# A change to a kernel

A Trainium2 kernel in raw Bass. Each change is traced through the code before it is run; then its result is given, and at the end why.

## The inputs

From the reference program:

~~~python
D_MODEL = 1024
BATCH = 1
SEQ = 512
DEPTH = 1
D_MIX = D_MODEL
D_ATT = D_MIX // 2
D_HYENA = D_MIX - D_ATT
DIFF_HEAD_DIM = 64
V_HEAD_DIM = 2 * DIFF_HEAD_DIM
N_DIFF_HEADS = D_ATT // V_HEAD_DIM
N_HYENA_GROUPS = 8
HYENA_GROUP_DIM = D_HYENA // N_HYENA_GROUPS
D_IN = 3 * D_ATT + 3 * D_HYENA
HYENA_SHORT_CONV = 3
HYENA_EMB_DIM = 33
HYENA_FILTER_ORDER = 64
HYENA_DECAY_TARGET = 1e-2
HYENA_FAST_DECAY = 0.3
HYENA_SLOW_DECAY = 1.5
D_FF = 2816
REL_BUCKETS = 32
REL_MAX_DIST = 128
Q_BLOCK = 128
RMS_EPS = 1e-6
kernel_name = "hymba_diffattn_hyena_macaron_encoder"
F32 = jnp.float32
_drawn_inputs = setup_inputs
def setup_inputs(seed: int = 0) -> dict:
    key = jax.random.key(seed)
    ks = iter(jax.random.split(key, 48))
    def nrm(shape, scale):
        return jax.random.normal(next(ks), shape, F32) * scale
    def gain(shape):
        return 1.0 + nrm(shape, 0.02)
    D, L, FO, E = D_MODEL, DEPTH, HYENA_FILTER_ORDER, HYENA_EMB_DIM
    return {
        "x": nrm((BATCH, SEQ, D), 1.0),
        "rel_bias": nrm((REL_BUCKETS, N_DIFF_HEADS), 0.2),
        "ffn1_norm": gain((L, D)),
        "ffn1_w_gate": nrm((L, D, D_FF), D ** -0.5),
        "ffn1_w_up": nrm((L, D, D_FF), D ** -0.5),
        "ffn1_w_down": nrm((L, D_FF, D), D_FF ** -0.5),
        "mix_norm": gain((L, D)),
        "w_in": nrm((L, D, D_IN), D ** -0.5),
        "lambda_q1": nrm((L, DIFF_HEAD_DIM), 0.1),
        "lambda_k1": nrm((L, DIFF_HEAD_DIM), 0.1),
        "lambda_q2": nrm((L, DIFF_HEAD_DIM), 0.1),
        "lambda_k2": nrm((L, DIFF_HEAD_DIM), 0.1),
        "diff_subln": gain((L, V_HEAD_DIM)),
        "hy_conv_w": nrm((L, HYENA_SHORT_CONV, 3 * D_HYENA), HYENA_SHORT_CONV ** -0.5),
        "hy_conv_b": nrm((L, 3 * D_HYENA), 0.02),
        "hy_f_w1": nrm((L, E, FO), E ** -0.5),
        "hy_f_b1": nrm((L, FO), 0.02),
        "hy_f_w2": nrm((L, FO, FO), FO ** -0.5),
        "hy_f_b2": nrm((L, FO), 0.02),
        "hy_f_w3": nrm((L, FO, FO), FO ** -0.5),
        "hy_f_b3": nrm((L, FO), 0.02),
        "hy_f_w4": nrm((L, FO, 2 * D_HYENA), FO ** -0.5),
        "hy_f_freq": gain((L, FO)),
        "hy_bias": nrm((L, D_HYENA), 1.0),
        "hy_out_norm": gain((L, D_HYENA)),
        "w_out": nrm((L, D_MIX, D), D_MIX ** -0.5),
        "ffn2_norm": gain((L, D)),
        "ffn2_w_gate": nrm((L, D, D_FF), D ** -0.5),
        "ffn2_w_up": nrm((L, D, D_FF), D ** -0.5),
        "ffn2_w_down": nrm((L, D_FF, D), D_FF ** -0.5),
        "final_norm": gain((D,)),
    }
def setup_inputs(seed=0):
    import zlib
    import numpy as np
    out = dict(_drawn_inputs(seed))
    spreads = {}
    factors = {'ffn1_norm': 4.617,
     'lambda_k1': 8.0,
     'lambda_q2': 8.0,
     'diff_subln': 7.276,
     'hy_conv_b': 2.856,
     'hy_f_b1': 3.487,
     'hy_f_b2': 3.319,
     'hy_f_b3': 2.706,
     'hy_f_freq': 5.004,
     'hy_out_norm': 5.692,
     'ffn2_norm': 8.0,
     'final_norm': 2.777}
    for name, (base, spread) in spreads.items():
        noise = np.random.default_rng([zlib.crc32(name.encode()), seed]).standard_normal(out[name].shape)
        drawn = base * np.exp(spread * noise) if base else spread * noise
        out[name] = __import__('jax').numpy.asarray(drawn.astype(out[name].dtype))
    for name, factor in factors.items():
        out[name] = (out[name] * factor).astype(out[name].dtype)
    return out
~~~

## The kernel

This version passes the check below. Parts that the changes do not touch are left out, as marked.

~~~python
from contextlib import ExitStack
import math
import numpy as np
import concourse.bass as bass
from concourse import mybir
F32 = mybir.dt.float32
F32R = mybir.dt.float32r
ALU = mybir.AluOpType
ACT = mybir.ActivationFunctionType
AX = mybir.AxisListType
P = 128
D = 1024
S = 512
FF = 2816
KD = D // P
NF = FF // P
NT = S // P
HEADS = 4
DK = 64
# ... lines 20 to 29 left out
RAW = 4
SPLIT = 2
# ... lines 32 to 35 left out
N_OUT = N_MIX + 6 * HEADS
N_FF2 = N_OUT + KD
# ... lines 38 to 44 stand in the diff
SEQ += [(m, h) for h in range(HEADS) for m in ((0, 1, 2, 3) if h < 3 else (0, 1, 3, 2))]
TILE_OF = {mg: n for n, mg in enumerate(SEQ)}
TAPPED = [n for n, (m, g) in enumerate(SEQ) if m >= 3]
FQ = S // 2
FORWARD_BANKS = (4, 5, 6, 7)
INV_BANKS = (4, 5, 1, 4)
# ... lines 51 to 56 left out
COLS = {}
# ... lines 58 to 67 left out
def build(nc, a, out):
    ctx = ExitStack()
    with ctx:
        def sem(name):
            return ctx.enter_context(nc.semaphore(name))
# ... lines 73 to 75 left out
        def place(name, shape, dt=F32, at=None):
            size = 4 * int(np.prod(shape[1:]))
            if at is None:
                line = LINE if size >= 512 else 32
                at = base + (top[0] - base + line - 1) // line * line
                top[0] = at + size
            t = nc.alloc_sbuf_tensor_at(name, shape, dt, offset=at)
            return t, at
        resid, resid_at = place("resid", [P, KD, S])
        x_hi, x_hi_at = place("x_hi", [P, KD, S], F32R)
        x_lo, x_lo_at = place("x_lo", [P, KD, S], F32R)
        raw, _ = place("raw", [P, RAW, 8, P])
        w_hi, _ = place("w_hi", [P, SPLIT, 8, P], F32R)
        w_lo, _ = place("w_lo", [P, SPLIT, 8, P], F32R)
        ident, _ = place("ident", [P, P])
        ones, _ = place("ones", [P, P])
        halves, _ = place("halves", [P, P])
        cols, _ = place("cols", [P, NCOLS])
        eps, _ = place("eps", [P, 1])
        rinv, _ = place("rinv", [P, S])
        ssq, _ = place("ssq", [P, S])
        lam_in, lam_in_at = place("lam_in", [P, 4, DK])
        lam, _ = place("lam", [P, 8])
        mix_r, _ = place("mix_r", [P, 48])
        soft, _ = place("soft", [P, 8])
        x_r, _ = place("x_r", [P, 16])
        k_hi, k_hi_at = place("k_hi", [P, S], F32R)
        cos_t, _ = place("cos_t", [P, NT, FQ])
        sin_t, _ = place("sin_t", [P, NT, FQ])
        cos_u, _ = place("cos_u", [P, 2, FQ])
        sin_u, _ = place("sin_u", [P, 2, FQ])
        cos_i, _ = place("cos_i", [P, 2, FQ + 1])
        sin_i, _ = place("sin_i", [P, 2, FQ])
# ... lines 109 to 111 left out
        mlp_k, _ = place("mlp_k", [P, S])
        _, vec_at = place("vec_room", [P, 2, S])
        hid_at = top[0]
        h_hi, _ = place("h_hi", [P, NF, S], F32R)
        h_lo, _ = place("h_lo", [P, NF, S], F32R)
# ... lines 117 to 122 left out
        bias, bias_at = place("bias", [P, 2, bias_w])
        q_t, q_t_at = place("q_t", [P, S])
        k_t, k_t_at = place("k_t", [P, S])
        v_t, _ = place("v_t", [P, S])
        v_nat, _ = place("v_nat", [P, NT, P])
# ... lines 128 to 130 left out
        zpad, _ = place("zpad", [P, 3, 520])
        x0c, _ = place("x0c", [P, NG, S])
        vx, _ = place("vx", [P, NG, S])
        vx_nat, vx_nat_at = place("vx_nat", [P, NT, S])
        q_hi, _ = place("q_hi", [P, S], F32R)
        assert top[0] <= end
        q_lo, _ = place("q_lo", [P, S], F32R, at=q_t_at)
        k_lo, _ = place("k_lo", [P, S], F32R, at=k_t_at)
        sq, _ = place("sq", [P, 2, S], at=silu_at)
        logit, _ = place("logit", [P, 2, S], at=silu_at)
        prob, _ = place("prob", [P, 2, S], at=tmp2_at)
        conv, _ = place("conv", [P, 2, S], at=vec_at)
        vec, _ = place("vec", [HEADS, 2 * S], at=vec_at)
        decay, _ = place("decay", [P, NT, S], at=attn_at)
        w4, _ = place("w4", [P, D_HY], at=att_o_at)
        w4_back, _ = place("w4_back", [P, D_HY], at=att_o_at + 4 * S)
        bias_row, _ = place("bias_row", [1, D_HY], at=att_o_at + 8 * S)
        end_u, _ = place("end_u", [1, FQ], at=att_o_at + 12 * S)
        ksig, _ = place("ksig", [P, 4, S], at=attn_t_at)
        kern_p, _ = place("kern_p", [P, NT, S], at=resid_at)
        kern_q, _ = place("kern_q", [P, NT, S], at=resid_at + 4 * NT * S)
        sig0, _ = place("sig0", [P, 4, S], at=hsum_at)
        sig1, _ = place("sig1", [P, 4, S], at=vx_nat_at)
        prod, _ = place("prod", [P, 4, S], at=hdiff_at)
# ... lines 155 to 161 stand in the diff
        w2, _ = place("w2", [FO, FO], at=lam_in_at + 4 * FO)
        w3, _ = place("w3", [FO, 2 * FO], at=lam_in_at + 8 * FO)
        rel, _ = place("rel", [BUCKETS, HEADS], at=late_at + 4 * (4 * S + FO))
        onehot, _ = place("onehot", [BUCKETS, 2 * S], at=late_at + 4 * 5 * S)
        ma_hi, _ = place("ma_hi", [P, HEADS, S], F32R, at=q_t_at)
        ma_lo, _ = place("ma_lo", [P, HEADS, S], F32R, at=tmp2_at)
        mh_hi, _ = place("mh_hi", [P, NG, S], F32R, at=hdiff_at)
        mh_lo, _ = place("mh_lo", [P, NG, S], F32R, at=vx_nat_at)
        x_fin, _ = place("x_fin", [P, KD, S], at=x_lo_at)
        o_nat, _ = place("o_nat", [P, NT, D], at=x_hi_at)
        rcol, _ = place("rcol", [P, 8], at=silu_at)
        bank = [ctx.enter_context(nc.psum_tensor(f"bank{i}", [P, S], F32)) for i in range(8)]
        vec_dram = nc.dram_tensor("vec_dram", [HEADS, 2 * S], F32, kind="Internal").ap()
# ... lines 175 to 191 stand in the diff
        tok_inv, tok_spread = sem("tok_inv"), sem("tok_spread")
        gate_scaled, gate_act, up_scaled, h_made, h_hi_made, h_split = (
            sem(n) for n in ("gate_scaled", "gate_act", "up_scaled", "h_made", "h_hi_made", "h_split"))
        mlp_sum, mlp_arg, mlp_act, vec_sum, vec_set = (
            sem(n) for n in ("mlp_sum", "mlp_arg", "mlp_act", "vec_sum", "vec_set"))
        lam_dot, lam_exp = sem("lam_dot"), sem("lam_exp")
        w4_set, filt_sum, filt_read, filt_set = sem("w4_set"), sem("filt_sum"), sem("filt_read"), sem("filt_set")
        resid_saved, resid_back = sem("resid_saved"), sem("resid_back")
        qk_hi_made, qk_split = sem("qk_hi_made"), sem("qk_split")
        proj_read, score_sum, logit_set, prob_set, attn_set, r0_set = (
            sem(n) for n in ("proj_read", "score_sum", "logit_set", "prob_set", "attn_set", "r0_set"))
        v_turned, v_set, attn_turned, attn_t_set, pv_sum, att_sq, att_o_set = (
            sem(n) for n in ("v_turned", "v_set", "attn_turned", "attn_t_set", "pv_sum", "att_sq", "att_o_set"))
        tap_set, vx_set, vx_turned, vx_nat_set = (
            sem(n) for n in ("tap_set", "vx_set", "vx_turned", "vx_nat_set"))
# ... lines 207 to 210 left out
        hy_sq, hy_col_sum, hy_root, hy_inv, hy_wide, hy_spread, hy_scaled, mh_hi_made, mh_split = (
            sem(n) for n in ("hy_sq", "hy_col_sum", "hy_root", "hy_inv", "hy_wide", "hy_spread", "hy_scaled",
                             "mh_hi_made", "mh_split"))
        att_col_sum, att_mean, att_root, att_inv, att_spread, att_scaled, ma_hi_made, ma_split, out_sum = (
            sem(n) for n in ("att_col_sum", "att_mean", "att_root", "att_inv", "att_spread", "att_scaled",
                             "ma_hi_made", "ma_split", "out_sum"))
        fin_set, fin_turned, col_sum, col_root, rcol_set, out_even, out_odd = (
            sem(n) for n in ("fin_set", "fin_turned", "col_sum", "col_root", "rcol_set", "out_even", "out_odd"))
        dve_chain = sem("dve_chain")
        def wait(eng, s, count):
            if not (isinstance(count, int) and count <= 0):
                eng.wait_ge(s, count)
        def number(n0, stride=0, i=0):
            return n0 + i * stride if stride else n0
        def col(name, k=0):
# ... lines 226 to 231 stand in the diff
        block = ctx.enter_context(nc.Block())
        @block.sync
        def _(sp):
            def load(src, kb, n0, stride=0, i=0):
                slot = n0 % RAW
                wait(sp, w_split, number(n0 - RAW + 1, stride, i))
                dst = raw[:, slot, 0:kb, :]
                if src.shape[1] != kb:
                    dst = dst.rearrange("p (k j) c -> p k (j c)", j=2)
                sp.dma_start(dst, src).then_inc(raw_landed[slot], 16)
            def others():
                sp.dma_start(z_t[:], a["c_z"]).then_inc(mlp_landed, 16)
                sp.dma_start(lam_in[:].rearrange("p k d -> p (k d)"), a["lambdas"].to_broadcast([P, 4 * DK])).then_inc(lam_landed, 16)
                sp.dma_start(rel[:], a["rel_bias"]).then_inc(late_landed, 16)
                sp.dma_start(onehot[:], a["c_onehot"]).then_inc(late_landed, 16)
                sp.dma_start(cos_t[:], a["c_cos"].rearrange("(t p) f -> p t f", p=P)).then_inc(dft_landed, 16)
                sp.dma_start(sin_t[:], a["c_sin"].rearrange("(t p) f -> p t f", p=P)).then_inc(dft_landed, 16)
                sp.dma_start(cos_u[:], a["c_cos_u"].rearrange("(t p) f -> p t f", p=P)).then_inc(dft_landed, 16)
                sp.dma_start(sin_u[:], a["c_sin_u"].rearrange("(t p) f -> p t f", p=P)).then_inc(dft_landed, 16)
                sp.dma_start(cos_i[:], a["c_cos_i"].rearrange("(t p) f -> p t f", p=P)).then_inc(dft_landed, 16)
                sp.dma_start(sin_i[:], a["c_sin_i"].rearrange("(t p) f -> p t f", p=P)).then_inc(dft_landed, 16)
            def mlp_weights():
                sp.wait_ge(lam_dot, 2)
                for dst, name in ((w1[:], "hy_f_w1"), (w2[:], "hy_f_w2"), (w3[:, 0:FO], "hy_f_w3"), (w3[:, FO:P], "hy_f_w3")):
                    sp.dma_start(dst, a[name][0]).then_inc(mlp_landed, 16)
            def gate_up(wg, wu, n_first):
                g, u = (w.rearrange("f p k c -> (f p) k c") for w in (wg, wu))
                def body(i):
                    for b in range(2):
# ... lines 261 to 280 stand in the diff
                    body(0)
                    body(1)
                with sp.Fori(2, NF // 2) as i:
                    body(i)
            def down(wd, n_first):
                w = wd.rearrange("d p k c -> (d p) k c")
                with sp.Fori(0, 2) as i:
# ... lines 288 to 297 stand in the diff
            mlp_weights()
            down(a["ffn1_w_down"], N_DOWN1)
            w = a["w_in"]
            for n, (m, g) in enumerate(SEQ):
                load(w[NG * m + g], KD, N_MIX + n)
                if n == 3:
                    sp.wait_ge(w_used, N_MIX)
                    sp.dma_start(decay[:], a["c_decay"].rearrange("(t p) c -> p t c", p=P)).then_inc(filt_landed, 16)
                    for half in range(2):
                        rows = slice(half * FO, (half + 1) * FO)
                        sp.dma_start(w4[rows, :], a["hy_f_w4"][0][:, 0:D_HY]).then_inc(filt_landed, 16)
                        sp.dma_start(w4_back[rows, :], a["hy_f_w4"][0][:, D_HY:]).then_inc(filt_landed, 16)
                    sp.dma_start(bias_row[:], a["hy_bias"]).then_inc(filt_landed, 16)
                    sp.dma_start(end_u[:], a["c_end_u"]).then_inc(filt_landed, 16)
# ... lines 312 to 331 left out
        def _(pool):
            nc.gpsimd.memset(ones[:], 1.0).then_inc(consts_set, 1)
            nc.gpsimd.memset(eps[:], EPS).then_inc(consts_set, 1)
# ... lines 335 to 339 left out
            def squares(s):
                wait(pool, ssq_summed, s - 1)
                pool.wait_ge(ssq_added, (KD + 1) * (s - 1) + 1)
                nc.gpsimd.memset(ssq[:], 0.0).then_inc(ssq_added, 1)
                with pool.Fori(0, KD // 2) as i:
                    for b in range(2):
# ... lines 346 to 353 stand in the diff
            pool.wait_ge(w_used, N_MIX)
            nc.gpsimd.memset(zpad[:], 0.0).then_inc(pads_set, 1)
            for h in range(HEADS):
                wait(pool, logit_set, 2 * NT * (h - 1))
                toeplitz = bass.AP(vec_dram.tensor, vec_dram.offset + h * 2 * S, [[1, P], [1, bias_w]])
                pool.dma_start(bias[:, h % 2, :], toeplitz).then_inc(bias_landed[h % 2], 16)
            squares(2)
            squares(3)
# ... lines 362 to 368 stand in the diff
                wait(act, w_used, number(n0 - SPLIT + 1, stride, i))
                nc.scalar.copy(w_hi[:, half, 0:kb, :], raw[:, slot, 0:kb, :]).then_inc(w_hi_made, 1)
            def resid_block(s, j, stride=0, i=0, middle=None):
                at = number(j, stride, i)
                def square():
                    act.wait_ge(ssq_added, number((KD + 1) * (s - 1) + j + 1, stride, i))
                    nc.scalar.activation(sq[:, j % 2, :], resid[:, at, :], ACT.Square).then_inc(resid_sq, 1)
# ... lines 376 to 378 left out
                if s < 3:
                    nc.scalar.activation(x_hi[:, at, :], resid[:, at, :], ACT.Copy,
                                         scale=cols[:, bass.ds(at + COLS[GAIN[s]], 1)]).then_inc(x_hi_made, 1)
# ... lines 382 to 384 left out
            def root(s):
                act.wait_ge(ssq_summed, s)
                nc.scalar.activation(x_r[:, 4:8], bank[7][:, 0:NT], ACT.Sqrt, bias=eps[:], scale=1.0 / D).then_inc(root_made, 1)
# ... lines 388 to 391 left out
            def gate_up(ffn, n_first, i, first=False):
                for b in range(2):
                    f0 = NF * ffn + b
                    n = n_first + 2 * b
                    early = first and b == 0
                    head = early and ffn == 0
# ... lines 398 to 415 stand in the diff
            def down(s, i, last=False, sines=False):
                for j in range(4):
# ... lines 418 to 421 left out
                            mlp_sin((4 * i + j) // 2 - 1)
                    resid_block(s, j, 4, i, middle=(lambda: split(8, N_MIX + 1)) if (s, i, j) == (1, 1, 3) else None)
# ... lines 424 to 453 stand in the diff
            with act.Fori(1, NF // 2) as i:
# ... lines 455 to 457 left out
            def exps(h, qb):
                for c in range(2):
                    n = 2 * (NT * h + qb) + c
                    act.wait_ge(logit_set, n + 1)
                    wait(act, attn_set, NT * h + qb)
                    at = 16 + 2 * (NT * h + qb) + c
                    nc.scalar.activation(prob[:, c, :], logit[:, c, :], ACT.Exp, bias=stat[:, c:c + 1],
                                         scale=-1.0, accum_out=stat[:, at:at + 1]).then_inc(prob_set, 1)
            def tap(n):
# ... lines 467 to 470 left out
                dst = x0c[:, g, :] if m == 3 else conv[:, m - 4, :]
                nc.scalar.activation(dst, zpad[:, m - 3, 1:S + 1], ACT.Identity, bias=col("conv_b", 4 * (m - 3) + g),
                                     scale=col("conv_w", 12 + 4 * (m - 3) + g)).then_inc(tap_set, 1)
# ... lines 474 to 480 left out
            def qk_high(h, m):
                hi, src = ((q_hi, q_t), (k_hi, k_t))[m]
# ... lines 483 to 514 left out
            def att_roots(part):
                h0, h1 = ATT_ROOTS[part]
                act.wait_ge(att_mean, h1)
                nc.scalar.activation(stat[:, 80 + NT * h0:80 + NT * h1], stat[:, 64 + NT * h0:64 + NT * h1], ACT.Sqrt,
                                     bias=eps[:], scale=1.0 / P).then_inc(att_root, 1)
# ... lines 520 to 643 left out
        def _(dve):
# ... lines 645 to 649 left out
            def split(kb, n0, stride=0, i=0):
                slot, half = n0 % RAW, n0 % SPLIT
                dve.wait_ge(w_hi_made, number(n0 + 1, stride, i))
                nc.vector.tensor_tensor(w_lo[:, half, 0:kb, :], raw[:, slot, 0:kb, :],
                                        w_hi[:, half, 0:kb, :].bitcast(F32), ALU.subtract).then_inc(w_split, 1)
            def resid_add(s, j, stride=0, i=0):
                at = number(j, stride, i)
                per = PER_BLOCK[s]
                if s == 2:
                    if j % 2 == 0:
                        dve.wait_ge(out_sum, j // 2 + 1)
                    else:
                        dve.wait_ge(w_used, N_OUT + OUT_TILES.index((0, j // 2)) + 1)
                    dve.wait_ge(resid_back, 16)
                    acc = bank[OUT_BANKS[j // 2][j % 2]][:]
                else:
                    dve.wait_ge(w_used, number(N_STAGE[s] + per * (j + 1), per * stride, i))
                    acc = bank[4 + j % 2][:]
                if s == 2:
                    ins = nc.vector.tensor_tensor(resid[:, at, :], resid[:, at, :], acc, ALU.add)
                else:
                    ins = nc.vector.scalar_tensor_tensor(resid[:, at, :], acc, 0.5, resid[:, at, :], ALU.mult, ALU.add)
                ins.then_inc(resid_set, 1)
            def x_low(j):
# ... lines 674 to 684 stand in the diff
            def x_rinv():
                dve.wait_ge(x_spread, 1)
                nc.vector.tensor_copy(rinv[:], bank[7][:]).then_inc(rinv_made, 1)
                dve.wait_ge(rinv_made, 1)
            def resid_split(s, j, stride=0, i=0):
                at = number(j, stride, i)
                dve.wait_ge(x_hi_made, number(KD * s + j + 1, stride, i))
                nc.vector.scalar_tensor_tensor(x_lo[:, at, :], resid[:, at, :], cols[:, bass.ds(at + COLS[GAIN[s]], 1)],
                                               x_hi[:, at, :].bitcast(F32), ALU.mult, ALU.subtract).then_inc(x_split, 1)
            def invert(s):
                dve.wait_ge(root_made, s)
                nc.vector.reciprocal(x_r[:, 8:12], x_r[:, 4:8]).then_inc(tok_inv, 1)
# ... lines 697 to 700 left out
            def mlp_argument(k):
# ... lines 702 to 711 left out
                def turns():
                    link(nc.vector.tensor_scalar(turns_of, turns_of, ROUND, None, ALU.subtract))
# ... lines 714 to 720 left out
            def gate_up(ffn, n_first, i, first=False):
                for b in range(2):
                    f0 = NF * ffn + b
                    n = n_first + 2 * b
                    early = first and b == 0
                    head = early and ffn == 0
# ... lines 727 to 735 stand in the diff
                        invert(2 * ffn)
# ... lines 737 to 743 stand in the diff
                    if early and not head:
                        split(8, n + 3, 4, i)
# ... lines 746 to 750 left out
                    nc.vector.tensor_tensor(h_lo[:, at, :], bank[2 + b][:], h_hi[:, at, :].bitcast(F32),
                                            ALU.subtract).then_inc(h_split, 1)
            def down(s, i, last=False, arguments=False):
                for j in range(4):
# ... lines 755 to 764 left out
                    else:
                        at = number(j, 4, i)
# ... lines 767 to 781 stand in the diff
                gate_up(0, N_FF1, i, first=i == 0)
            for k in range(2):
                dve.wait_ge(vec_sum, k + 1)
                nc.vector.tensor_scalar(vec[:, k * S:(k + 1) * S], bank[4 + k][0:HEADS, :], DK ** 0.5, None,
                                        ALU.mult).then_inc(vec_set, 1)
            dve.wait_ge(lam_landed, 16)
            for k in range(2):
                nc.vector.tensor_tensor_reduce(lam_in[:, 2 * k, :], lam_in[:, 2 * k, :], lam_in[:, 2 * k + 1, :], 1.0, 0.0,
                                               ALU.mult, ALU.add, lam[:, k:k + 1]).then_inc(lam_dot, 1)
# ... lines 791 to 798 left out
            def project(n):
# ... lines 800 to 802 left out
                dst = (q_t, k_t, v_t)[m][:] if m < 3 else zpad[:, m - 3, 1:S + 1]
                if m == 0:
                    src, r = (x.rearrange("p (t q) -> p t q", t=NT) for x in (src, r))
                    dst = back_to_front(dst)
                nc.vector.tensor_tensor(dst, src, r, ALU.mult).then_inc(proj_read, 1)
            def split_qk(h, m):
                dve.wait_ge(qk_hi_made, 2 * h + m + 1)
                lo, src, hi = ((q_lo, q_t, q_hi), (k_lo, k_t, k_hi))[m]
                nc.vector.tensor_tensor(lo[:], src[:], hi[:].bitcast(F32), ALU.subtract).then_inc(qk_split, 1)
            def filters(t):
# ... lines 813 to 818 left out
                else:
                    nc.vector.tensor_tensor(hsum[:, 0, :], total, decay[:, 0, :], ALU.mult).then_inc(filt_read, 1)
                    dve.wait_ge(filt_read, 1)
                    first = hsum[0:1, 0, :]
# ... lines 823 to 828 left out
            def taps(n):
                m, g = SEQ[n]
                dst = x0c[:, g, :] if m == 3 else conv[:, m - 4, :]
# ... lines 832 to 864 left out
            def kernel_spectrum(k):
# ... lines 866 to 868 left out
                dst = kern_p if k < 2 else kern_q
# ... lines 870 to 1137 left out
        def _(pe):
            def tile(dst, operand, n0, stride=0, i=0, first=True, last=True, ready=None, between=None):
                half = n0 % SPLIT
                pe.wait_ge(w_split, number(n0 + 1, stride, i))
                kb = len(operand)
                for k, (hi, lo) in enumerate(operand):
                    if ready:
                        pe.wait_ge(ready[0], ready[1] + k + 1)
                    nc.tensor.matmul(dst, w_hi[:, half, k, :], hi, start=first and k == 0, stop=False)
                    nc.tensor.matmul(dst, w_hi[:, half, k, :], lo, start=False, stop=False)
                    ins = nc.tensor.matmul(dst, w_lo[:, half, k, :], hi, start=False, stop=last and k == kb - 1)
                    if between and k in between:
                        between[k]()
                ins.then_inc(w_used, 1)
            x_ops = [(x_hi[:, k, :], x_lo[:, k, :]) for k in range(KD)]
            h_ops = [(h_hi[:, k, :], h_lo[:, k, :]) for k in range(NF)]
            def sum_squares(s):
                pe.wait_ge(ssq_added, (KD + 1) * s + 1)
                for t in range(NT):
                    ins = nc.tensor.matmul(bank[7][:, t:t + 1], ssq[:, t * P:(t + 1) * P], ones[:, 0:1], start=True, stop=True)
                ins.then_inc(ssq_summed, 1)
            def spread_tokens(s):
                pe.wait_ge(tok_inv, s)
                for t in range(NT):
                    ins = nc.tensor.transpose(bank[7][:, t * P:(t + 1) * P], x_r[:, 8 + t:9 + t].to_broadcast([P, P]), ident[:])
                ins.then_inc(tok_spread, 1)
            def gate_up(ffn, n_first, i, first=False):
                for b in range(2):
                    f0 = NF * ffn + b
                    n = n_first + 2 * b
# ... lines 1168 to 1175 stand in the diff
                    if first and b == 0:
                        sum_squares(2 * ffn)
                    wait(pe, h_split, number(f0 - 1, 2, i))
                    tile(bank[2 + b][:], x_ops, n + 1, 4, i,
                         between={KD // 2: lambda: spread_tokens(2 * ffn)} if first and b == 0 else None)
            def down(s, i, first=False, mlps=False):
                for j in range(4):
                    if mlps and 4 * i + j in (1, 3, 5):
                        mlp((4 * i + j) // 2)
                    wait(pe, resid_set, number(KD * (s - 1) + j - 1, 4, i))
                    for c, (k0, kb) in enumerate(CHUNKS):
                        tile(bank[4 + j % 2][:], h_ops[k0:k0 + kb], N_STAGE[s] + 3 * j + c, 12, i,
                             first=c == 0, last=c == 2,
                             ready=(h_split, NF * (s // 2) + k0) if first and j == 0 else None)
            def mlp(k):
                src = z_t[:] if k == 0 else act3[0:FO, :]
                if k == 0:
# ... lines 1193 to 1207 stand in the diff
                for t in range(NT):
                    ins = nc.tensor.transpose(bank[7][:, t * P:(t + 1) * P], x_r[:, 8 + t:9 + t].to_broadcast([P, P]), ident[:])
                ins.then_inc(x_spread, 1)
            pe.wait_ge(consts_set, 1)
# ... lines 1212 to 1219 stand in the diff
            for k in range(2):
                nc.tensor.matmul(bank[4 + k][0:HEADS, :], rel[:], onehot[:, k * S:(k + 1) * S],
# ... lines 1222 to 1224 left out
            pe.wait_ge(vec_set, 2)
            down(1, 0, first=True, mlps=True)
            down(1, 1, mlps=True)
            def project(n, between=None):
                wait(pe, proj_read, n - 1)
                if n == 23:
                    pe.wait_ge(long_read, 3)
                tile(bank[n % 2][:], x_ops, N_MIX + n, ready=(x_split, KD) if n == 0 else None, between=between)
            def scores(h, qb):
                for c in range(2):
                    wait(pe, logit_set, 2 * (NT * h + qb) + c - 1)
                    part, block = slice(DK * c, DK * (c + 1)), slice(qb * P, (qb + 1) * P)
# ... lines 1237 to 1277 left out
            def forward(f):
                pe.wait_ge(vx_nat_set, NG)
                wait(pe, spec_read, f)
                for k, table in enumerate((cos_u, cos_u, sin_u, sin_u)):
                    part = slice(f * P, (f + 1) * P)
# ... lines 1283 to 1330 left out
            def inverse(g):
# ... lines 1332 to 1336 left out
                dst, part = bank[INV_BANKS[g]], slice(g * P, (g + 1) * P)
# ... lines 1338 to 1370 left out
            def out_half(n, jj):
                part, pair = OUT_TILES[n]
# ... lines 1373 to 1382 left out
                hi, lo = ((ma_hi, ma_lo), (mh_hi, mh_lo))[part]
                half = n % SPLIT
                dst = bank[OUT_BANKS[pair][jj]][:]
# ... lines 1386 to 1397 left out
            def first_out(between):
# ... lines 1399 to 1401 left out
                for k in range(4):
                    pe.wait_ge(mh_split, k + 1)
                    for jj in range(2):
                        dst = bank[OUT_BANKS[0][jj]][:]
# ... lines 1406 to 1521 left out
def constants():
# ... lines 1523 to 1541 left out
    hi, lo = math.log(1e-2) / 0.3, math.log(1e-2) / 1.5
    deltas = np.linspace(lo, hi, D_HY, dtype=np.float32)
# ... lines 1544 to 1553 left out
    onehot = np.zeros((BUCKETS, 2 * S))
    onehot[bucket, np.arange(2 * S - 1)] = 1.0
# ... lines 1556 to 1562 stand in the diff
    columns = np.zeros((P, NCOLS), dtype=np.float32)
    for name, key in (("ffn1_norm", "ffn1_norm"), ("mix_norm", "mix_norm"), ("ffn2_norm", "ffn2_norm"), ("final_norm", "final_norm"),
# ... lines 1565 to 1567 left out
    for n, key in enumerate(("hy_f_b1", "hy_f_b2", "hy_f_b3", "hy_f_freq")):
        columns[:, COLS["mlp"] + n] = np.tile(get(key).reshape(FO), 2)
    lambdas = np.concatenate([get(name).reshape(1, DK) for name in ("lambda_q1", "lambda_k1", "lambda_q2", "lambda_k2")], axis=1)
    made = {"x_t": get("x")[0].T, "columns": columns, "lambdas": lambdas}
# ... lines 1572 to 1589 left out
~~~

## The check

Each version is built for the chip and then run in the instruction-level simulator with its race detector on. The run must end, and the outputs must be finite and agree with the reference within bounds. A version can fail by a data race, a semaphore race, a deadlock, NaN or inf, wrong values, a read of memory that it has not written, or a refusal by the build. The simulator fills memory that was never written with NaN and refuses most reads of bytes that still belong to an earlier tile. The race detector takes semaphore waits and drains, with what follows from them, as order. Queue order serves between TensorE's matmuls and transposes, except in the row-tile case below; on another engine it does not order a compute instruction's write after an earlier compute instruction's read, whatever the distance. It also counts as data races, when nothing orders them, two engines on one PSUM bank and 32-partition quadrant, reads included; two matmuls from different row tiles of one tiling mode into one bank and quadrant; and two Pool instructions in which different Q7 cores both read or both write the same 16 partitions, the cores being counted from each operand's start partition. A wait on an engine's compute instruction covers its earlier compute instructions. Most reads of SBUF or PSUM bytes last written under another tensor's name are refused, padding included.

## Change 1, to the kernel above

~~~diff
--- before.py
+++ after.py
@@ -38,7 +38,8 @@
 N_DOWN2 = N_FF2 + 2 * NF
 N_END = N_DOWN2 + 3 * KD
 assert all(n % RAW == 0 for n in (N_DOWN1, N_MIX, N_OUT, N_FF2, N_DOWN2, N_END))
-WARM = 10
+WARM = 16
+PIECES = ((0, 2), (2, 4), (4, 8))
 OUT_TILES = [(1, 0), (1, 1), (1, 2), (1, 3), (0, 0), (0, 1), (0, 2), (0, 3)]
 OUT_BANKS = [(0, 1), (2, 3), (4, 5), (6, 7)]
 SEQ = [(4, 0), (5, 0), (4, 1), (5, 1), (4, 2), (5, 2), (4, 3), (5, 3)]
@@ -155,7 +156,9 @@
         hy_o, _ = place("hy_o", [P, NG, S], at=hsum_at)
         squares_h, _ = place("squares_h", [P, NG, S], at=hdiff_at)
         stat, _ = place("stat", [P, 256], at=lam_in_at)
-        x_nat, _ = place("x_nat", [P, NT, D], at=hid_at)
+        sq8, _ = place("sq8", [P, KD, S], at=hid_at)
+        w_hi2, _ = place("w_hi2", [P, 2, 8, P], F32R, at=hid_at + 4 * KD * S)
+        w_lo2, _ = place("w_lo2", [P, 2, 8, P], F32R, at=hid_at + 4 * (KD * S + 2 * 8 * P))
         late_at = hid_at + 4 * (2 * NF - 7) * S
         z_t, _ = place("z_t", [EMB, S], at=k_hi_at)
         w1, _ = place("w1", [EMB, FO], at=lam_in_at)
@@ -175,17 +178,17 @@
         resid_dram = nc.dram_tensor("resid_dram", [P, KD, S], F32, kind="Internal").ap()
         raw_landed = [sem(f"raw_landed{i}") for i in range(RAW)]
         w_hi_made, w_split, w_used = sem("w_hi_made"), sem("w_split"), sem("w_used")
-        early_landed = [sem(f"early_landed{n}") for n in range(2)]
+        early_landed = [sem(f"early_landed{n}") for n in range(4)]
         early_hi, early_split = sem("early_hi"), sem("early_split")
         x_landed = [sem(f"x_landed{k}") for k in range(KD)]
-        tokens_landed = [sem(f"tokens_landed{t}") for t in range(NT)]
         ident_landed, cols_landed, mlp_landed, lam_landed, dft_landed, late_landed, filt_landed = (
             sem(n) for n in ("ident_landed", "cols_landed", "mlp_landed", "lam_landed",
                              "dft_landed", "late_landed", "filt_landed"))
         vec_stored, stored = sem("vec_stored"), sem("stored")
         bias_landed = [sem(f"bias_landed{i}") for i in range(2)]
         consts_set, halves_zero, pads_set = sem("consts_set"), sem("halves_zero"), sem("pads_set")
-        x_sq, x_root, x_inv, x_spread = (sem(n) for n in ("x_sq", "x_root", "x_inv", "x_spread"))
+        x_sq, x_added, x_summed, x_root, x_inv, x_spread = (
+            sem(n) for n in ("x_sq", "x_added", "x_summed", "x_root", "x_inv", "x_spread"))
         resid_set, resid_sq, ssq_added, x_hi_made, x_split = (
             sem(n) for n in ("resid_set", "resid_sq", "ssq_added", "x_hi_made", "x_split"))
         ssq_summed, root_made, rinv_made = sem("ssq_summed"), sem("root_made"), sem("rinv_made")
@@ -226,6 +229,10 @@
             return cols[:, COLS[name] + k:COLS[name] + k + 1]
         def back_to_front(ap):
             return bass.AP(ap.tensor, ap.offset + P - 1, [ap.ap[0], [P, NT], [-1, P]])
+        def piece(eng, w, n, part):
+            k0, k1 = PIECES[part]
+            eng.dma_start(raw[:, n, k0:k1, :], w[0:P, k0:k1, :]).then_inc(
+                raw_landed[n] if part == 2 else early_landed[2 * part + n], 16)
         GAIN = ["ffn1_norm", "mix_norm", "ffn2_norm", "final_norm"]
         N_STAGE = [0, N_DOWN1, N_OUT, N_DOWN2]
         PER_BLOCK = [0, 3, 1, 3]
@@ -261,20 +268,20 @@
                         load(g[bass.ds((i * 2 + b) * P, P), :, :], KD, n_first + 2 * b, 4, i)
                         load(u[bass.ds((i * 2 + b) * P, P), :, :], KD, n_first + 2 * b + 1, 4, i)
                 if n_first == N_FF1:
+                    piece(sp, g, 0, 0)
                     x_block(0)
-                    first_half(g, 0)
-                    first_half(u, 1)
-                    x_block(2)
-                    x_block(3)
-                    second_half(g, 0)
-                    second_half(u, 1)
+                    x_block(1)
+                    piece(sp, g, 0, 1)
+                    piece(sp, u, 1, 1)
+                    for j in range(2, 4):
+                        x_block(j)
+                    piece(sp, g, 0, 2)
+                    piece(sp, u, 1, 2)
                     for j in range(4, KD):
                         x_block(j)
                     load(g[P:2 * P, :, :], KD, 2)
                     load(u[P:2 * P, :, :], KD, 3)
                     sp.dma_start(ident[:], a["c_ident"]).then_inc(ident_landed, 16)
-                    for t in range(NT):
-                        sp.dma_start(x_nat[:, t, :], a["x"][0][t * P:(t + 1) * P, :]).then_inc(tokens_landed[t], 16)
                     body(1)
                     others()
                 else:
@@ -288,10 +295,6 @@
                     for j in range(4):
                         for c, (k0, kb) in enumerate(CHUNKS):
                             load(w[bass.ds((i * 4 + j) * P, P), k0:k0 + kb, :], kb, n_first + 3 * j + c, 12, i)
-            def first_half(w, n):
-                sp.dma_start(raw[:, n, 0:KD // 2, :], w[0:P, 0:KD // 2, :]).then_inc(early_landed[n], 16)
-            def second_half(w, n):
-                sp.dma_start(raw[:, n, KD // 2:, :], w[0:P, KD // 2:, :]).then_inc(raw_landed[n], 16)
             def x_block(j):
                 sp.dma_start(resid[:, j, :], a["x_t"][j * P:(j + 1) * P, :]).then_inc(x_landed[j], 16)
             gate_up(a["ffn1_w_gate"], a["ffn1_w_up"], N_FF1)
@@ -346,8 +349,8 @@
                         pool.wait_ge(resid_sq, number(KD * (s - 1) + b + 1, 2, i))
                         pool.wait_ge(ssq_added, number((KD + 1) * (s - 1) + b + 2, 2, i))
                         nc.gpsimd.tensor_tensor(ssq[:], ssq[:], sq[:, b, :], ALU.add).then_inc(ssq_added, 1)
+            pool.wait_ge(vec_set, 2)
             nc.gpsimd.memset(ssq[:], 0.0).then_inc(ssq_added, 1)
-            pool.wait_ge(vec_set, 2)
             pool.dma_start(vec_dram, vec[:]).then_inc(vec_stored, 16)
             squares(1)
             pool.wait_ge(vec_stored, 16)
@@ -362,7 +365,7 @@
         @block.scalar
         def _(act):
             act.dma_start(cols[:], a["columns"]).then_inc(cols_landed, 16)
-            act.dma_start(resid[:, 1, :], a["x_t"][P:2 * P, :]).then_inc(x_landed[1], 16)
+            piece(act, a["ffn1_w_up"].rearrange("f p k c -> (f p) k c"), 1, 0)
             def split(kb, n0, stride=0, i=0):
                 slot, half = n0 % RAW, n0 % SPLIT
                 act.wait_ge(raw_landed[slot], number(16 * (n0 // RAW + 1), 16 * stride // RAW, i))
@@ -398,18 +401,20 @@
                     if not (first and b == 1) and not head:
                         split(8, n + 1, 4, i)
                     if head:
-                        split(8, 2)
-                        split(8, 3)
-                        x_squares()
+                        early_split(2)
+                        x_squares(0, 4)
+                        early_split(3)
+                        x_squares(4, 8)
                         x_roots()
                         nc.scalar.activation(x_r[:, 13:14], eps[:], ACT.Silu)
+                        split(8, 4)
                     elif early:
                         root(2 * ffn)
                         split(8, n + 2, 4, i)
                     act.wait_ge(gate_scaled, number(f0 + 1, 2, i))
                     wait(act, h_made, number(f0 - 1, 2, i))
                     nc.scalar.activation(silu[:, b, :], bank[b][:], ACT.Silu).then_inc(gate_act, 1)
-                    if not head:
+                    if not (first and ffn == 0):
                         split(8, n + (3 if early else 2), 4, i)
                     act.wait_ge(h_made, number(f0 + 1, 2, i))
                     nc.scalar.copy(h_hi[:, number(b, 2, i), :], bank[2 + b][:]).then_inc(h_hi_made, 1)
@@ -424,30 +429,32 @@
             def x_high(j):
                 act.wait_ge(x_landed[j], 16)
                 nc.scalar.activation(x_hi[:, j, :], resid[:, j, :], ACT.Copy, scale=col("ffn1_norm", j)).then_inc(x_hi_made, 1)
-            def half_split(n, second):
-                act.wait_ge(raw_landed[n] if second else early_landed[n], 16)
-                part = slice(KD // 2 * second, KD // 2 * (second + 1))
-                nc.scalar.copy(w_hi[:, n, part, :], raw[:, n, part, :]).then_inc(w_hi_made if second else early_hi, 1)
-            def x_squares():
-                for t in range(NT):
-                    act.wait_ge(tokens_landed[t], 16)
-                    wait(act, x_sq, t)
-                    nc.scalar.activation(sq[:].rearrange("p b s -> p (b s)"), x_nat[:, t, :], ACT.Square,
-                                         accum_out=x_r[:, t:t + 1]).then_inc(x_sq, 1)
+            def piece_split(n, part):
+                k0, k1 = PIECES[part]
+                act.wait_ge(raw_landed[n] if part == 2 else early_landed[2 * part + n], 16)
+                nc.scalar.copy(w_hi[:, n, k0:k1, :], raw[:, n, k0:k1, :]).then_inc(w_hi_made if part == 2 else early_hi, 1)
+            def early_split(n):
+                act.wait_ge(raw_landed[n], 16)
+                nc.scalar.copy(w_hi2[:, n - 2, :, :], raw[:, n, :, :]).then_inc(w_hi_made, 1)
+            def x_squares(j0, j1):
+                for j in range(j0, j1):
+                    nc.scalar.activation(sq8[:, j, :], resid[:, j, :], ACT.Square).then_inc(x_sq, 1)
             def x_roots():
-                act.wait_ge(x_sq, NT)
-                nc.scalar.activation(x_r[:, 4:8], x_r[:, 0:4], ACT.Sqrt, bias=eps[:], scale=1.0 / D).then_inc(x_root, 1)
+                act.wait_ge(x_summed, 1)
+                nc.scalar.activation(x_r[:, 4:8], bank[7][:, 0:NT], ACT.Sqrt, bias=eps[:], scale=1.0 / D).then_inc(x_root, 1)
             act.wait_ge(consts_set, 4)
             nc.scalar.activation(x_r[:, 12:13], eps[:], ACT.Sqrt)
-            half_split(0, 0)
+            piece_split(0, 0)
             act.wait_ge(cols_landed, 16)
             x_high(0)
-            half_split(1, 0)
+            piece_split(1, 0)
             x_high(1)
+            piece_split(0, 1)
+            piece_split(1, 1)
             x_high(2)
             x_high(3)
-            half_split(0, 1)
-            half_split(1, 1)
+            piece_split(0, 2)
+            piece_split(1, 2)
             for j in range(4, KD):
                 x_high(j)
             gate_up(0, N_FF1, 0, first=True)
@@ -674,11 +681,24 @@
                 dve.wait_ge(x_hi_made, j + 1)
                 nc.vector.scalar_tensor_tensor(x_lo[:, j, :], resid[:, j, :], col("ffn1_norm", j),
                                                x_hi[:, j, :].bitcast(F32), ALU.mult, ALU.subtract).then_inc(x_split, 1)
-            def half_split(n, second):
-                part = slice(KD // 2 * second, KD // 2 * (second + 1))
-                dve.wait_ge(w_hi_made if second else early_hi, n + 1)
-                nc.vector.tensor_tensor(w_lo[:, n, part, :], raw[:, n, part, :], w_hi[:, n, part, :].bitcast(F32),
-                                        ALU.subtract).then_inc(w_split if second else early_split, 1)
+            def piece_split(n, part):
+                k0, k1 = PIECES[part]
+                if part == 2:
+                    dve.wait_ge(w_hi_made, n + 1)
+                else:
+                    dve.wait_ge(early_hi, 2 * part + n + 1)
+                nc.vector.tensor_tensor(w_lo[:, n, k0:k1, :], raw[:, n, k0:k1, :], w_hi[:, n, k0:k1, :].bitcast(F32),
+                                        ALU.subtract).then_inc(w_split if part == 2 else early_split, 1)
+            def later_split(n):
+                dve.wait_ge(w_hi_made, n + 1)
+                nc.vector.tensor_tensor(w_lo2[:, n - 2, :, :], raw[:, n, :, :], w_hi2[:, n - 2, :, :].bitcast(F32),
+                                        ALU.subtract).then_inc(w_split, 1)
+            def x_sums(j0, j1):
+                for j in range(j0, j1):
+                    dve.wait_ge(x_sq, j + 1)
+                    if j > 1:
+                        dve.wait_ge(x_added, j - 1)
+                    nc.vector.tensor_tensor(ssq[:], sq8[:, 0, :] if j == 1 else ssq[:], sq8[:, j, :], ALU.add).then_inc(x_added, 1)
             def x_inverse():
                 dve.wait_ge(x_root, 1)
                 nc.vector.reciprocal(x_r[:, 8:12], x_r[:, 4:8]).then_inc(x_inv, 1)
@@ -727,9 +747,12 @@
                     if not (first and b == 1) and not head:
                         split(8, n + 1, 4, i)
                     if head:
-                        split(8, 2)
-                        split(8, 3)
+                        later_split(2)
+                        x_sums(1, 4)
+                        later_split(3)
+                        x_sums(4, 8)
                         x_inverse()
+                        split(8, 4)
                         x_rinv()
                     elif early:
                         split(8, n + 2, 4, i)
@@ -737,7 +760,7 @@
                         widen_rinv(2 * ffn)
                     dve.wait_ge(w_used, number(n + 1, 4, i))
                     nc.vector.tensor_tensor(bank[b][:], bank[b][:], rinv[:], ALU.mult).then_inc(gate_scaled, 1)
-                    if not early:
+                    if not early and not (first and ffn == 0):
                         split(8, n + 2, 4, i)
                     dve.wait_ge(w_used, number(n + 2, 4, i))
                     nc.vector.tensor_tensor(bank[2 + b][:], bank[2 + b][:], rinv[:], ALU.mult).then_inc(up_scaled, 1)
@@ -767,15 +790,17 @@
                         dve.wait_ge(resid_set, number(KD * (s - 1) + j + 1, 4, i))
                         nc.vector.tensor_scalar(x_fin[:, at, :], resid[:, at, :],
                                                 cols[:, bass.ds(at + COLS["final_norm"], 1)], None, ALU.mult).then_inc(fin_set, 1)
-            half_split(0, 0)
+            piece_split(0, 0)
             dve.wait_ge(cols_landed, 16)
             x_low(0)
-            half_split(1, 0)
+            piece_split(1, 0)
             x_low(1)
+            piece_split(0, 1)
+            piece_split(1, 1)
             x_low(2)
             x_low(3)
-            half_split(0, 1)
-            half_split(1, 1)
+            piece_split(0, 2)
+            piece_split(1, 2)
             for j in range(4, KD):
                 x_low(j)
             for i in range(4):
@@ -1168,8 +1193,9 @@
                     if first and ffn == 0:
                         if b == 0:
                             continue
-                        tile(bank[1][:], x_ops, 2)
-                        tile(bank[3][:], x_ops, 3, between={2: x_spreads})
+                        late_tile(bank[1][:], 2)
+                        x_sum()
+                        late_tile(bank[3][:], 3, between={3: x_spreads})
                         continue
                     wait(pe, gate_act, number(f0 - 1, 2, i))
                     tile(bank[b][:], x_ops, n, 4, i, ready=(x_split, 16 * ffn) if first and b == 0 else None)
@@ -1193,15 +1219,46 @@
                     pe.wait_ge(mlp_landed, 16 * 5)
                 wait(pe, mlp_act, k)
                 nc.tensor.matmul(bank[6][0:P if k == 2 else FO, :], (w1, w2, w3)[k][:], src, start=True, stop=True).then_inc(mlp_sum, 1)
-            def x_part(n, k):
+            def early_ready(n, k):
+                for part, (k0, k1) in enumerate(PIECES):
+                    if k == k0 and part == 2:
+                        pe.wait_ge(w_split, n + 1)
+                    elif k == k0:
+                        pe.wait_ge(early_split, 2 * part + n + 1)
+            def high_ready(n, k):
+                for part, (k0, k1) in enumerate(PIECES):
+                    if k == k0 and part == 2:
+                        pe.wait_ge(w_hi_made, n + 1)
+                    elif k == k0:
+                        pe.wait_ge(early_hi, 2 * part + n + 1)
+            def x_part(k):
+                hi, lo = x_ops[k]
+                pe.wait_ge(x_hi_made, k + 1)
+                for n in range(2):
+                    high_ready(n, k)
+                    nc.tensor.matmul(bank[2 * n][:], w_hi[:, n, k, :], hi, start=k == 0, stop=False)
+                for n in range(2):
+                    early_ready(n, k)
+                    nc.tensor.matmul(bank[2 * n][:], w_lo[:, n, k, :], hi, start=False, stop=False)
                 pe.wait_ge(x_split, k + 1)
-                pe.wait_ge(early_split if k < KD // 2 else w_split, n + 1)
-                hi, lo = x_ops[k]
-                nc.tensor.matmul(bank[2 * n][:], w_hi[:, n, k, :], hi, start=k == 0, stop=False)
-                nc.tensor.matmul(bank[2 * n][:], w_hi[:, n, k, :], lo, start=False, stop=False)
-                ins = nc.tensor.matmul(bank[2 * n][:], w_lo[:, n, k, :], hi, start=False, stop=k == KD - 1)
-                if k == KD - 1:
-                    ins.then_inc(w_used, 1)
+                for n in range(2):
+                    ins = nc.tensor.matmul(bank[2 * n][:], w_hi[:, n, k, :], lo, start=False, stop=k == KD - 1)
+                    if k == KD - 1:
+                        ins.then_inc(w_used, 1)
+            def late_tile(dst, n, between=None):
+                pe.wait_ge(w_split, n + 1)
+                for k, (hi, lo) in enumerate(x_ops):
+                    nc.tensor.matmul(dst, w_hi2[:, n - 2, k, :], hi, start=k == 0, stop=False)
+                    nc.tensor.matmul(dst, w_hi2[:, n - 2, k, :], lo, start=False, stop=False)
+                    ins = nc.tensor.matmul(dst, w_lo2[:, n - 2, k, :], hi, start=False, stop=k == KD - 1)
+                    if between and k in between:
+                        between[k]()
+                ins.then_inc(w_used, 1)
+            def x_sum():
+                pe.wait_ge(x_added, KD - 1)
+                for t in range(NT):
+                    ins = nc.tensor.matmul(bank[7][:, t:t + 1], ssq[:, t * P:(t + 1) * P], ones[:, 0:1], start=True, stop=True)
+                ins.then_inc(x_summed, 1)
             def x_spreads():
                 pe.wait_ge(x_inv, 1)
                 pe.wait_ge(ident_landed, 16)
@@ -1212,8 +1269,7 @@
             for _ in range(WARM):
                 nc.tensor.matmul(bank[0][:, 0:P], ones[:], ones[:], start=True, stop=True)
             for k in range(KD):
-                for n in range(2):
-                    x_part(n, k)
+                x_part(k)
             for i in range(4):
                 gate_up(0, N_FF1, i, first=i == 0)
             pe.wait_ge(late_landed, 32)
@@ -1556,7 +1612,7 @@
     return {"c_ident": f32(np.eye(P)), "c_z": f32(z.T), "c_cos": f32(cos), "c_sin": f32(sin), "c_cos_u": f32(cos_u), "c_sin_u": f32(sin_u), "c_end_u": f32(end_u),
             "c_cos_i": f32(cos_i), "c_sin_i": f32(sin_i),
             "c_decay": f32(decay), "c_onehot": f32(onehot)}
-_INS = ["x", "rel_bias", "hy_f_w1", "hy_f_w2", "hy_f_w3", "hy_f_w4", "hy_bias", "w_out"]
+_INS = ["rel_bias", "hy_f_w1", "hy_f_w2", "hy_f_w3", "hy_f_w4", "hy_bias", "w_out"]
 _TILED = ["ffn1_w_gate", "ffn1_w_up", "ffn1_w_down", "w_in", "ffn2_w_gate", "ffn2_w_up", "ffn2_w_down"]
 def layouts(inputs):
     get = lambda name: np.asarray(inputs[name])
~~~

### Trace

1. Hunks in order.
- Constants: `WARM` 10 to 16, `PIECES` (0,2),(2,4),(4,8).
- Placement: `x_nat` goes; `sq8`, `w_hi2`, `w_lo2` go at `hid_at`.
- Semaphores: `early_landed` has 4; `tokens_landed` goes; `x_added`, `x_summed` are new.
- SP: `piece` loads, `x_block(1)` moves here from ACT, token loads go.
- Pool: `vec_set` wait moves before the `ssq` memset.
- ACT: `piece_split`, `early_split(2/3)`, `x_squares` into `sq8`, `x_roots` from `bank[7]`, `split(8, 4)` moves earlier.
- DVE: matching splits, `later_split`, `x_sums` into `ssq`, `split(8, 4)` moves.
- PE: `x_part` reordered, `late_tile`, `x_sum`.
- Host: `x` leaves `_INS`.

2. Bytes at `hid_at`. `sq8` is 8*512*4 = 16384, `w_hi2` is 2*8*128*4 = 8192 at 16384, and `w_lo2` is 8192 at 24576, ending at 32768. `h_hi` is 22*2048 = 45056, so `sq8` lies on its blocks 0-7, `w_hi2` on 8-11, `w_lo2` on 12-15. `late_at` starts at 37*2048 = 75776, clear of all three. `top` does not move. Semaphores: minus 4, plus 2, plus 2.

3. Can `h_hi` overwrite something still read? ACT writes block 0 after `h_made` 1. DVE produces that after `x_sums` has read all of `sq8`. Block 8 comes at i=4, after `h_made` 9, which stands behind DVE's waits on `w_used` above 16. `late_tile` ends at `w_used` 4, so PE's reads of `w_hi2` and `w_lo2` are complete. Each block is rewritten as `h_hi` before it is read as `h_hi`.

4. Landing of pieces. `early_landed[2*part+n]` gives indices 0, 1 for part 0 and 2, 3 for part 1, one DMA each, the ACT-issued piece on index 1. Part 2 raises `raw_landed[n]` to 16. Load 4 waits `w_split >= 1` and then takes `raw_landed[0]` to 32; load 5 waits for 2. The first increment was waited for by ACT before `w_split` could rise, so two DMAs never fill one count together.

5. Is `raw` slot 0 free when load 4 writes it? `w_split` 1 comes from `piece_split(0, 2)` on DVE, which follows parts 0 and 1 there, and each waited for the ACT copy. All readers are covered. Slot 2 needs `w_split` 3, from `later_split(2)`, which waited `w_hi_made` 3. Slot 3 needs 4, from `later_split(3)`. Both close.

6. Early counts. ACT's order (0,0), (1,0), (0,1), (1,1) takes `early_hi` to 1, 2, 3, 4; the waits `2 * part + n + 1` ask for the same numbers. DVE's `early_split` rises in the same order. Part 2 gives `w_hi_made` and `w_split` 1 and 2. ACT's local function `early_split` hides the semaphore only within that block, where the semaphore is not used; DVE and PE still see the semaphore.

7. `x_part`. k=0: `x_hi_made` 1, `early_hi` 1 and 2, then high matmuls into banks 0 and 2 with start; `early_split` 1 and 2 before `w_lo`; `x_split` 1 before `x_lo`. k=2 asks for 3 and 4. k=3 needs no new weight wait, since its piece is 2:4. k=4 asks `w_hi_made` and `w_split` 1 and 2. k=7 stops each bank and raises `w_used` to 1, then 2. Does interleaving break accumulation? The Trainium skill's PSUM page ties the clearing of written-bits to one bank; these are two banks with one start each, and the warm matmuls in bank 0 precede its start. The three products are the same, in another order.

8. Block arrivals: `x_high(j)` waits `x_landed[j]`. SP now issues blocks 0, 1, 2, 3, then 4-7, once each; removing ACT's DMA for block 1 leaves exactly one. ACT's later squares follow those waits. The squares add no read of unlanded bytes.

9. `x_sums`. j=1 waits `x_sq` 2 and writes `sq8[0] + sq8[1]`, giving `x_added` 1. j=2 waits `x_sq` 3 and `x_added` 1. j=4 waits `x_added` 3, though `later_split(3)` lies between. j=7 waits 6 and raises it to 7. PE waits `KD - 1` = 7. No initial zero of `ssq` is needed because j=1 overwrites it all.

10. Does Pool's memset collide with this use of `ssq`? It now waits `vec_set` 2. DVE raises that after `vec_sum`, raised by PE after `x_sum`; both the DVE writes and the PE reads precede it. Could the delay block anybody? Outside Pool, the first need for `ssq_added` 1 is `resid_block(1, 0)` in `down`, and PE itself waits `vec_set` 2 before `down`. The vec matmuls need `late_landed`, not `ssq_added`, so there is no cycle.

11. Bank 7. `x_sum` writes columns 0-3, with `ssq` as stationary operand, giving token sums on partitions. ACT reads them after `x_summed` 1. DVE inverts after `x_root`, and PE's transposes wait `x_inv` 1, behind ACT's read. DVE copies after `x_spread`. Bank 3 is the matmul target meanwhile, so no shared bank.

12. Cycle test around head. ACT: copy 2, squares 0-3, copy 3, squares 4-7, root, `split(8, 4)`. The last waits `w_used` 3 and `raw_landed[0]` 32. PE's `late_tile` 2 needs only `w_split` 3, then `x_sum` needs `x_added` 7; both precede the root. Load 4 needs `w_split` 1. DVE inverts before `split(8, 4)`, so PE's wait for `x_inv` in tile 3 at k=3 is not behind that split. `x_rinv` then gets `x_spread`. ACT's first Silu needs `gate_scaled`, after it. Every link has a supplier.

13. Later weight order. With the b=1 split of the first trip removed on both engines, the sequence is 2, 3, 4, then 5, 6 in i=1 b=0 and 7, 8 in b=1. `w_hi_made` and `w_split` keep n+1. Slot half 0 was last read by tile 0; `w_used` 3 covers it, and DVE inherits that through `w_hi_made` 5. Tile 5 waits `w_used` 4.

14. Dtypes: `w_hi2` and `w_lo2` are F32R outputs, as their matmul operands require; DVE reads `w_hi2` bitcast. GpSimd touches no PSUM. Whether left-out lines still use `a["x"]` is not printed; the layout uses `get("x")`, which stays.

15. Forecast: no fault found. The riskiest new access is Pool's memset of `ssq` against PE's `x_sum` read; the moved `pool.wait_ge(vec_set, 2)` closes it. The reused `hid_at` region is next, closed by `h_made` and `w_used`. The version is expected to pass.

Verdict before the run: it passes the check (chance of passing: 90 in 100).

### Result

The version passed the check.

## Why change 1 passed

A near version deadlocked:

~~~text
DeadlockException: Deadlock detected!
simulate(): machine quiescent with 45 timeline(s) still parked — deadlock:
  core 0 I-1778: parked on SemWait { wait: SyncWait { sync_type: semaphore, id: 144, ant_name: Some("x_hi_made"), wait_mode: sem_ge_imm, wait_value: Some(9), wait_reg: None }, receive_overhead_ns: 7 }
  core 0 I-3441: parked on SemWait { wait: SyncWait { sync_type: semaphore, id: 105, ant_name: Some("w_split"), wait_mode: sem_ge_imm, wait_value: Some(49), wait_reg: None }, receive_overhead_ns: 29 }
~~~

From that version to this one:

~~~diff
--- before.py
+++ after.py
@@ -351,4 +351,5 @@
                         nc.gpsimd.tensor_tensor(ssq[:], ssq[:], sq[:, b, :], ALU.add).then_inc(ssq_added, 1)
             pool.wait_ge(vec_set, 2)
+            nc.gpsimd.memset(ssq[:], 0.0).then_inc(ssq_added, 1)
             pool.dma_start(vec_dram, vec[:]).then_inc(vec_stored, 16)
             squares(1)
@@ -1612,5 +1613,5 @@
             "c_cos_i": f32(cos_i), "c_sin_i": f32(sin_i),
             "c_decay": f32(decay), "c_onehot": f32(onehot)}
-_INS = ["x", "rel_bias", "hy_f_w1", "hy_f_w2", "hy_f_w3", "hy_f_w4", "hy_bias", "w_out"]
+_INS = ["rel_bias", "hy_f_w1", "hy_f_w2", "hy_f_w3", "hy_f_w4", "hy_bias", "w_out"]
 _TILED = ["ffn1_w_gate", "ffn1_w_up", "ffn1_w_down", "w_in", "ffn2_w_gate", "ffn2_w_up", "ffn2_w_down"]
 def layouts(inputs):
~~~

The most fragile place is Pool's moved `memset(ssq[:], 0.0)`. Two things in the code depend on its place.

First, it supplies `ssq_added` 1. `squares(1)` waits for 1, and so does the first `square()` of `resid_block(1, 0)`. The near version lacks only this memset and its increment; its `_INS` difference adds no wait. Its Pool therefore parks in `squares(1)`, and ACT parks before `x_hi_made` 9. The message's wait for `x_hi_made` 9 matches DVE's `resid_split(1, 0)`, which asks `KD * 1 + 0 + 1`. The wait for `w_split` 49 is likely a PE tile or an SP load behind it; the message names no engine. The zero itself is not needed there, since `squares` clears `ssq` again, but the count is.

Second, the memset must not hit `ssq` while head uses it. DVE's `x_sums` now writes it and PE's `x_sum` reads it. `pool.wait_ge(vec_set, 2)` stands before the memset. DVE raises `vec_set` after its sums and after waiting for `vec_sum`, which follows `x_sum` on PE. No `ssq_added` wait stands before `vec_set` in the printed lines, so this closes no cycle. In the earlier kernel head did not use `ssq`, so the memset could come first.

On a chip. No chip run of this version is shown, and a pass in the simulator leaves that open.

The trace in hindsight. The forecast was right. Step 10 decided it: it names both the order after `x_sum` and the need for `ssq_added` 1. Step 13 is false in "Tile 5 waits `w_used` 4": PE's tile 5 waits `w_split` 6, and ACT's split for tile 5 waits `w_used` 5 - 2 + 1 = 4. Step 3 takes the supplier of `h_made` from left-out lines, and step 10 does so for `vec_sum`. Step 12 is inexact in "ACT's first Silu needs `gate_scaled`": the first Silu is the one on `x_r[:, 13:14]`, which has no wait of its own, and it is the first Silu on `bank[0]` that waits. The result settles step 14's doubt: no left-out line needs "x" in `_INS`.

To carry over. When an accumulator gets an earlier user and its first clear moves, check both that the clear follows the last new reader and that its increment still feeds every count that starts from 1.
